# A change to a kernel

A Trainium2 kernel in raw Bass. Each change is traced through the code before it is run; then its result is given, and at the end why.

## The inputs

From the reference program:

~~~python
D_MODEL = 1024
BATCH = 1
SEQ = 256
DEPTH = 2
CHUNK = 64
N_MIXERS = 2
DA_HEADS = 8
DA_HEAD_DIM = 64
DA_V_DIM = 2 * DA_HEAD_DIM
DA_PROJ = 3 * DA_HEADS * 2 * DA_HEAD_DIM
Q_BLOCK = 128
GLA_HEADS = 4
GLA_KEY_WIDTH = D_MODEL // 2
GLA_VAL_WIDTH = D_MODEL
GLA_DK = GLA_KEY_WIDTH // GLA_HEADS
GLA_DV = GLA_VAL_WIDTH // GLA_HEADS
GLA_PROJ = 2 * GLA_KEY_WIDTH + 2 * GLA_VAL_WIDTH
GLA_GATE_RANK = 16
GLA_TAU = 16.0
FFN_DIM = 2816
N_EXPERTS = 8
TOP_K = 2
EXPERT_DIM = 3584
EXPERT_BLOCK = 256
NORM_EPS = 1e-6
kernel_name = "hybrid_diffattn_gla_moe_adaln_encoder"
_drawn_inputs = setup_inputs
def setup_inputs(seed: int = 0) -> dict:
    key = jax.random.key(seed)
    ks = iter(jax.random.split(key, 40))
    n_a = (DEPTH + 1) // 2
    n_b = DEPTH // 2
    D = D_MODEL
    def nrm(shape, scale):
        return jax.random.normal(next(ks), shape, jnp.float32) * scale
    def gain(shape):
        return 1.0 + nrm(shape, 0.05)
    return {
        "x": nrm((BATCH, SEQ, D), 1.0),
        "c": nrm((BATCH, D), 1.0),
        "ada_w": nrm((DEPTH, D, 6 * D), D ** -0.5),
        "ada_b": nrm((DEPTH, 6 * D), 0.02),
        "norm1_g": gain((DEPTH, D)),
        "norm2_g": gain((DEPTH, D)),
        "da_w_in": nrm((n_a, D, DA_PROJ), D ** -0.5),
        "da_q_gain": gain((n_a, 2, DA_HEAD_DIM)),
        "da_k_gain": gain((n_a, 2, DA_HEAD_DIM)),
        "da_lam_q1": nrm((n_a, DA_HEAD_DIM), 0.1),
        "da_lam_k1": nrm((n_a, DA_HEAD_DIM), 0.1),
        "da_lam_q2": nrm((n_a, DA_HEAD_DIM), 0.1),
        "da_lam_k2": nrm((n_a, DA_HEAD_DIM), 0.1),
        "da_subln_g": gain((n_a, DA_V_DIM)),
        "da_w_out": nrm((n_a, DA_HEADS * DA_V_DIM, D), (DA_HEADS * DA_V_DIM) ** -0.5),
        "gla_w_in": nrm((n_b, D, GLA_PROJ), D ** -0.5),
        "gla_w_a1": nrm((n_b, D, GLA_GATE_RANK), D ** -0.5),
        "gla_w_a2": nrm((n_b, GLA_GATE_RANK, GLA_KEY_WIDTH), GLA_GATE_RANK ** -0.5),
        "gla_b_a": nrm((n_b, GLA_KEY_WIDTH), 0.1),
        "gla_out_g": gain((n_b, GLA_DV)),
        "gla_w_out": nrm((n_b, GLA_VAL_WIDTH, D), GLA_VAL_WIDTH ** -0.5),
        "ffn_w1": nrm((n_a, D, FFN_DIM), D ** -0.5),
        "ffn_w3": nrm((n_a, D, FFN_DIM), D ** -0.5),
        "ffn_w2": nrm((n_a, FFN_DIM, D), FFN_DIM ** -0.5),
        "moe_router": nrm((n_b, D, N_EXPERTS), D ** -0.5),
        "moe_w1": nrm((n_b, N_EXPERTS, D, EXPERT_DIM), D ** -0.5),
        "moe_w3": nrm((n_b, N_EXPERTS, D, EXPERT_DIM), D ** -0.5),
        "moe_w2": nrm((n_b, N_EXPERTS, EXPERT_DIM, D), EXPERT_DIM ** -0.5),
    }
def setup_inputs(seed=0):
    import zlib
    import numpy as np
    out = dict(_drawn_inputs(seed))
    spreads = {}
    factors = {'da_k_gain': 3.006, 'da_lam_q1': 6.995, 'da_lam_k1': 8.0}
    for name, (base, spread) in spreads.items():
        noise = np.random.default_rng([zlib.crc32(name.encode()), seed]).standard_normal(out[name].shape)
        drawn = base * np.exp(spread * noise) if base else spread * noise
        out[name] = __import__('jax').numpy.asarray(drawn.astype(out[name].dtype))
    for name, factor in factors.items():
        out[name] = (out[name] * factor).astype(out[name].dtype)
    return out
~~~

## The kernel

This version passes the check below. Parts that the changes do not touch are left out, as marked.

~~~python
import math
from contextlib import ExitStack
import concourse.bass as bass
from concourse import mybir
ALU = mybir.AluOpType
ACT = mybir.ActivationFunctionType
AX_X = mybir.AxisListType.X
F32 = mybir.dt.float32
F32R = mybir.dt.float32r
I32 = mybir.dt.int32
P = 128
D = 1024
S = 256
TT = S // P
KT = D // P
CHUNK = 64
EPS = 1e-6
H = 8
DH = 64
LAMBDA_INIT = 0.8 - 0.6 * math.exp(-0.3 * 0)
GH = 4
DV = D // GH
NC = S // CHUNK
GLA_RANK = 16
GLA_TAU = 16.0
FFN = 2816
FT = FFN // P
NE = 8
EF = 3584
FW = 512
FPC = FW // P
ECW = [1024, 1024, 1024, 512]
ECH = len(ECW)
EHALF = EF // FW
NCH = (FFN + FW - 1) // FW
HIDDEN = -1e30
SLOTS = 6
SLOT = KT * FW
SUB = 1024
PPC = SLOT // SUB
PIECES = 5
OVER = 3
AHEAD = PIECES - 1
# ... lines 44 to 59 left out
def parts_of(c):
    return ECW[c] // FW
def stream_of_expert():
    order = []
    for c in range(ECH):
        order += [(what, c, part) for what in ("w1", "w3") for part in range(parts_of(c))]
        if c:
            order += [("w2", c - 1, part) for part in range(parts_of(c - 1))]
    return order + [("w2", ECH - 1, part) for part in range(parts_of(ECH - 1))]
def build(nc, t):
    order = stream_before_experts()
    index = {key: i for i, key in enumerate(order)}
    PRE = len(order)
    eorder = stream_of_expert()
    PER = len(eorder)
    EQ = PER * PPC
# ... lines 76 to 83 left out
    FQ = len(fpieces)
# ... lines 85 to 87 left out
    TURN_AT = {g_last["w3", c] + 2: c for c in range(ECH)}
    SPREAD_AT = 5
    PT_AT = g_last["w3", 0] + 5
    GAIN_AT = g_last["w3", 1] + 5
    GATHER_AT = g_last["w3", ECH - 1] + 5
    proj_rank = {k: i + 1 for i, k in enumerate([k for k in order if k[0][:-1] in ("in", "out")])}
    ada_rank = {k: i + 1 for i, k in enumerate([k for k in order if k[0].startswith("ada")])}
    ROOT = {"norm0": 0, "qk": 1, "sub": 9, "norm1": 13, "norm2": 14, "gla": 15, "norm3": 19}
    with ExitStack() as ctx:
        def sb(name, shape, dt=F32):
            return ctx.enter_context(nc.sbuf_tensor(name, shape, dt))
        def sem(name):
            return ctx.enter_context(nc.semaphore(name))
        with ExitStack() as of_mixers:
            def sb_mixer(name, shape):
                return of_mixers.enter_context(nc.sbuf_tensor(name, shape, F32))
            V = sb_mixer("V", [P, TT, D])
# ... lines 105 to 123 left out
        NPAR = 8 + 16 + 16 + 96 + 5
# ... lines 125 to 132 left out
        eps = sb("eps", [P, 4])
        gq = sb("gq", [P, 8])
        rstd = sb("rstd", [P, KT, S])
        work = sb("work", [P, 2, 2048])
        small = sb("small", [P, 2, 16])
# ... lines 138 to 145 left out
        with ExitStack() as of_trunk:
            xT = of_trunk.enter_context(nc.sbuf_tensor("xT", [P, KT, S], F32))
            sq = of_trunk.enter_context(nc.sbuf_tensor("sq", [P, KT, S], F32))
        h_lo = sb("h_lo", [P, TT, D], F32R)
        h_hi = sb("h_hi", [P, TT, D], F32R)
        SUB_BANKS = (6, 0, 1, 2)
        psum = [ctx.enter_context(nc.psum_tensor(f"bank{i}", [P, 512], F32)) for i in range(8)]
# ... lines 153 to 168 left out
        s_root = sem("s_root")
# ... lines 170 to 186 left out
        s_oss = sem("s_oss")
        s_on = sem("s_on")
# ... lines 189 to 254 left out
        s_chain = sem("s_chain")
        s_achain = sem("s_achain")
# ... lines 257 to 266 left out
        def att(h):
            w = work[:, h % 2, :]
            return {"t1": w[:, 0:512].rearrange("p (m s) -> p m s", m=2),
                    "t0": w[:, 512:768].rearrange("p (m s) -> p m s", m=2),
                    "d1": w[:, 768:1024], "d0": w[:, 1024:1152], "pt": w[:, 1152:1536]}
# ... lines 272 to 291 left out
        before, lower_e = work[:, 1, 0:P], work[:, 1, P:P + NE * NE].rearrange("p (e o) -> p e o", e=NE)
# ... lines 293 to 297 left out
        def slot(i, n=SLOT):
            return ring[:, i % SLOTS, 0:n]
        def chunk_in(w, c0, n):
            return w[:, c0:c0 + n].rearrange("(k p) n -> p k n", p=P)
        def ffn_width(f):
            return min(FW, FFN - f * FW)
        def source(key):
# ... lines 305 to 316 left out
            if kind == "w2":
                return t["ffn_w2"][0][i * FW:i * FW + n, :].rearrange("(k p) n -> p k n", p=P), n // P, D
            return chunk_in(t["ffn_" + kind][0], i * FW, n), KT, n
        def slot_view(i, k, n):
            return ring[:, i % SLOTS, 0:k * n].rearrange("p (k n) -> p k n", k=k)
        def expert_source(e, i):
            what, c, part = eorder[i]
            own = slice(e, e + 1) if isinstance(e, int) else bass.ds(e, 1)
            if what == "w2":
                w = t["moe_w2"].rearrange("e (s k p) n -> s e p k n", p=P, k=FPC)
                return w[2 * c + part, own, :, :, :].rearrange("o p k n -> p (o k) n"), FPC, D
            n, c0 = ECW[c], 1024 * c
            if n == 1024:
                w = t["moe_" + what].rearrange("e (h k p) n -> e h p k n", p=P, k=FPC)
                return w[own, part, :, :, c0:c0 + n].rearrange("o p k n -> p (o k) n"), FPC, n
            w = t["moe_" + what].rearrange("e (k p) n -> e p k n", p=P)
            return w[own, :, :, c0:c0 + n].rearrange("o p k n -> p (o k) n"), KT, n
        def raw_tile(q):
            kind, f, j = fpieces[q]
            if kind == "w2":
                return slot_view(index[kind, f], ffn_width(f) // P, D)[:, j:j + 1, :]
            return slot_view(index[kind, f], KT, ffn_width(f))[:, :, j * P:(j + 1) * P]
        def split_tile(w, q):
            k = 1 if fpieces[q][0] == "w2" else KT
            return w[:, q % PIECES, :].rearrange("p (k n) -> p k n", k=k)
        def ring_slot(m, i):
            return PRE + m * PER + i
        def raw_piece(m, q):
            i, p = divmod(q, PPC)
            return ring[:, ring_slot(m, i) % SLOTS, p * SUB:(p + 1) * SUB]
        def piece_no(m, q):
            return FQ + m * EQ + q
        def wait_landed(eng, i):
            eng.wait_ge(landed[i % SLOTS], 16 * (i // SLOTS + 1))
        block = ctx.enter_context(nc.Block())
        @block.sync
        def _(sp):
# ... lines 354 to 360 left out
            def wait_used(key):
                kind, f = key
                if kind.startswith("ada"):
                    sp.wait_ge(ada_used, ada_rank[key])
                elif kind in ("w1", "w3", "w2"):
                    sp.wait_ge(lo_done, fpiece[kind, f, ffn_width(f) // P - 1] + 1)
                else:
                    sp.wait_ge(s_fill, 2 * proj_rank[key])
            def load(i, key):
                if i >= SLOTS:
                    wait_used(order[i - SLOTS])
                src, k, n = source(key)
                sp.dma_start(slot_view(i, k, n), src).then_inc(landed[i % SLOTS], 16)
            for i, key in enumerate(order):
                load(i, key)
# ... lines 376 to 381 left out
            for m in range(NE):
                for i in range(PER):
# ... lines 384 to 386 left out
                    else:
                        sp.wait_ge(slot_left, at - SLOTS - PRE + 1)
                    src, k, n = expert_source(m, i)
                    sp.dma_start(slot_view(at, k, n), src).then_inc(landed[at % SLOTS], 16)
            sp.wait_ge(s_fin, 1)
            for tt in range(TT):
# ... lines 393 to 395 left out
        def _(pool):
            n = [0]
            def link(ins):
                n[0] += 1
                ins.then_inc(s_gchain, 1)
                pool.wait_ge(s_gchain, n[0])
# ... lines 402 to 414 left out
            for j, width in enumerate((D, DH, P, DV)):
                last = nc.gpsimd.memset(eps[:, j:j + 1], width * EPS)
            last.then_inc(s_const, 1)
            pool.wait_ge(s_gn, 8)
# ... lines 419 to 424 left out
            for m in range(1, NE):
                for n in range(4):
                    tt, half = divmod(n, 2)
                    dst = x_acc[:, tt, half * 512:(half + 1) * 512]
                    pool.wait_ge(s_scb, 4 * (m - 1) + n + 1)
                    nc.gpsimd.tensor_tensor(dst, dst, scattered[:, n % 2, :], ALU.add).then_inc(s_add, 1)
        @block.tensor
        def _(pe):
# ... lines 433 to 444 left out
            def turn_third(l, third):
                n = 6 * l + third
                pe.wait_ge(ada_used, 2 * n + 2)
                if n:
                    pe.wait_ge(s_mod, n)
                for j in range(8):
                    last = nc.tensor.transpose(psum[6 + j // 4][:, (j % 4) * P:(j % 4 + 1) * P],
                                               ada_acc[:, n % 2, j * P:(j + 1) * P], ident[:])
                last.then_inc(s_modp, 1)
            def norm_sums(n, tiles=range(KT)):
                for k in tiles:
                    pe.wait_ge(s_sq, 8 * n + k + 1)
                    last = mm(psum[6][:, 0:S], ones[:], sq[:, k, :], start=(k == 0), stop=(k == KT - 1))
                if k == KT - 1:
                    last.then_inc(s_ssq, 1)
            def half_project(key, ready, token_major, g):
                i = index[key]
                w = slot_view(i, KT, FW)
                wait_landed(pe, i)
                src, signal, base = ready
                f = fill[0]
                if f >= 4:
                    pe.wait_ge(s_evac, f - 3)
                if token_major:
                    for k in range(KT):
                        pe.wait_ge(signal, base + k + 1)
                        last = mm(psum[f % 4][:, :], src[:, k, g * P:(g + 1) * P], w[:, k, :],
                                  start=(k == 0), stop=(k == KT - 1))
                else:
                    for j in range(2):
                        for k in range(KT):
                            pe.wait_ge(signal, base + k + 1)
                            m = 2 * g + j
                            last = mm(psum[f % 4][:, j * S:(j + 1) * S], w[:, k, m * P:(m + 1) * P], src[:, k, :],
                                      start=(k == 0), stop=(k == KT - 1))
                last.then_inc(s_fill, 1)
                fill[0] += 1
            def project(key, ready, token_major):
                for g in range(2):
                    half_project(key, ready, token_major, g)
            def qk_sums(f):
                pe.wait_ge(s_qsq, f + 1)
                if f >= 2:
                    pe.wait_ge(s_root, ROOT["qk"] + f - 1)
                mm(psum[4 + f % 2][:, :], halves[:], sq[:, 2 * (f % 4):2 * (f % 4) + 2, :],
                   start=True, stop=True).then_inc(s_qss, 1)
            norm_sums(0)
            pe.wait_ge(s_par, 1)
            pe.wait_ge(s_root, ROOT["norm0"] + 1)
            turn_third(0, 0)
            turn_third(0, 1)
# ... lines 496 to 503 left out
            def scores(h):
                if h >= 2:
                    pe.wait_ge(s_mx, h - 1)
                for m in range(2):
                    q = bufA[m * DH:(m + 1) * DH, h, :]
                    k = bufB[m * DH:(m + 1) * DH, h, :]
                    mm(psum[2 * (h % 2) + m][:, 0:S], q[:, P:S], k, start=True, stop=True)
                    last = mm(psum[2 * (h % 2) + m][:, S:S + P], q[:, 0:P], k[:, 0:P], start=True, stop=True)
                last.then_inc(s_sc, 1)
            def turn_map(h):
                a = att(h)
                pe.wait_ge(s_pd, h + 1)
                if h >= 1:
                    pe.wait_ge(s_pte, h)
                nc.tensor.transpose(psum[4][:, 0:P], a["d0"], ident[:])
                nc.tensor.transpose(psum[4][:, P:2 * P], a["d1"][:, 0:P], ident[:])
                nc.tensor.transpose(psum[4][:, 2 * P:3 * P], a["d1"][:, P:S], ident[:]).then_inc(s_pt, 1)
            def attend(h):
                a = att(h)
                pe.wait_ge(s_pte, h + 1)
                if h >= 1:
                    pe.wait_ge(s_oe, h)
                mm(psum[5][:, 0:S], V[:, 0, h * P:(h + 1) * P], a["pt"][:, 0:S], start=True, stop=False)
                mm(psum[5][:, P:S], V[:, 1, h * P:(h + 1) * P], a["pt"][:, S:S + P], start=False,
                   stop=True).then_inc(s_o, 1)
            def head_sums(g):
                pe.wait_ge(s_oe, 2 * g + 2)
                mm(psum[SUB_BANKS[g]][:, :], ones[:], sq[:, 2 * g:2 * g + 2, :], start=True, stop=True).then_inc(s_oss, 1)
            pe.wait_ge(s_qn, 8)
            pe.wait_ge(s_evac, 12)
            scores(0)
            scores(1)
            for h in range(H):
                if h + 2 < H:
                    scores(h + 2)
                turn_map(h)
                attend(h)
                if h == H - 2:
                    pe.wait_ge(s_mx, H)
                    for g in range(3):
                        head_sums(g)
            head_sums(3)
            pe.sem_inc(w_free, PIECES)
            project(("out0", 0), (oT, s_on, 0), False)
            half_project(("out0", 1), (oT, s_on, 0), False, 0)
            norm_sums(1, range(0, 2))
            half_project(("out0", 1), (oT, s_on, 0), False, 1)
            norm_sums(1, range(2, KT))
            pe.wait_ge(s_evac, 16)
            def hidden(what, f, j):
                q = fpiece[what, f, j]
                o = 0 if what == "w1" else S
                g = f * FPC + j
                if o == 0 and g >= 2:
                    pe.wait_ge(s_prod, g - 1)
                pe.wait_ge(lo_done, q + 1)
# ... lines 560 to 634 left out
            def chunk_state(c):
                r0, tt = (c % 2) * CHUNK, c // 2
                if c:
                    pe.wait_ge(s_st, c)
                else:
                    pe.wait_ge(s_ame, 1)
                for g in range(GH):
                    last = mm(psum[4 + g // 2][:, (g % 2) * DV:(g % 2 + 1) * DV], kdt[r0:r0 + CHUNK, g * TT + tt, :],
                              V[r0:r0 + CHUNK, tt, g * DV:(g + 1) * DV], start=True, stop=True)
                last.then_inc(s_kv, 1)
# ... lines 645 to 651 left out
            def head_out_sums(g):
                pe.wait_ge(s_goe, g + 1)
                if g == 2:
                    pe.wait_ge(s_mod, 12)
                for v in range(2):
                    last = mm(psum[4 + g][:, 0:S], ones[:], rstd[:, 2 * g + v, :],
                              start=(v == 0), stop=(v == 1))
                last.then_inc(s_gss, 1)
# ... lines 660 to 688 left out
            pe.wait_ge(s_evac, 32)
            def tokens_first(n, src, bank, done):
                tt, half = divmod(n, 2)
                for k in range(4):
                    last = nc.tensor.transpose(psum[bank][:, k * P:(k + 1) * P],
                                               src[:, half * 4 + k, tt * P:(tt + 1) * P], ident[:])
                last.then_inc(done, 1)
            for n in range(4):
# ... lines 697 to 709 left out
            def gather(m):
                pe.wait_ge(s_P, m + 1)
                for h, banks in ((h_hi, (0, 1)), (h_lo, (6, 7))):
                    for g, bank in enumerate(banks):
                        for k in range(4):
                            own = slice((4 * g + k) * P, (4 * g + k + 1) * P)
                            for tt in range(TT):
                                last = mm(psum[bank][:, k * P:(k + 1) * P], h[:, tt, own], Pm[:, tt, :],
                                          start=(tt == 0), stop=(tt == TT - 1))
                    last.then_inc(s_gt, 1)
            def spread(m):
                pe.wait_ge(s_eye, m)
                for n in range(4):
                    tt, half = divmod(n, 2)
                    to, own = PmT[:, tt * P:(tt + 1) * P], slice(half * 512, (half + 1) * 512)
                    mm(psum[2 + n][:, :], to, hg_1[0][:, (m - 1) % 2, own], start=True, stop=False)
                    mm(psum[2 + n][:, :], to, hg_1[1][:, (m - 1) % 2, own], start=False, stop=True).then_inc(s_sct, 1)
            def slots_turned(m):
                pe.wait_ge(s_gs, m + 1)
                for tt in range(TT):
                    nc.tensor.transpose(psum[7][:, tt * P:(tt + 1) * P], Pm[:, tt, :].bitcast(F32), ident[:])
                for tt in range(TT):
                    last = mm(psum[7][:, S:S + 1], Pm[:, tt, :].bitcast(F32), gsel[:, tt:tt + 1],
                              start=(tt == 0), stop=(tt == TT - 1))
                last.then_inc(s_gg, 1)
            def expert(m):
                for q in range(EQ):
                    i, p = divmod(q, PPC)
                    what, c, part = eorder[i]
                    Q = piece_no(m, q)
# ... lines 740 to 819 left out
        def _(act):
            A = nc.scalar.activation
            n_link = [0]
            def link(ins):
                n_link[0] += 1
                ins.then_inc(s_achain, 1)
                act.wait_ge(s_achain, n_link[0])
            def rows(dst, r0, src, n):
                act.dma_start(dst[r0:r0 + n, :], src).then_inc(s_small, 16)
            rows(row_a, 0, t["c"].rearrange("o (k p) -> (o k) p", p=P), 8)
            rows(row_a, 8, t["norm1_g"].rearrange("l (k p) -> (l k) p", p=P), 16)
# ... lines 831 to 835 left out
            act.wait_ge(s_lam, 1)
            A(lam[:, 2:4], lam[:, 0:2], ACT.Exp).then_inc(s_lame, 1)
            def squares(n):
                if n == 0:
                    act.wait_ge(s_constv, 1)
                for k in range(KT):
                    act.wait_ge(s_x, 8 * n + k + 1)
                    A(sq[:, k, :], xT[:, k, :], ACT.Square).then_inc(s_sq, 1)
            tiles_done = [0]
            def split_up_to(q_end):
                while tiles_done[0] <= min(q_end, FQ - 1):
                    q = tiles_done[0]
                    kind, f, j = fpieces[q]
                    wait_landed(act, index[kind, f])
                    act.wait_ge(w_free, q + 1)
                    A(split_tile(w_hi, q), raw_tile(q), ACT.Copy).then_inc(hi_done, 1)
                    tiles_done[0] += 1
            def shift(n):
                l, second = divmod(n, 2)
                c = 24 if second else 0
                act.wait_ge(s_mod, 6 * l + (4 if second else 1))
                for k in range(KT):
                    act.wait_ge(s_hp, 8 * n + k + 1)
                    if n == 1:
                        A(hg_hi[:, k, :], sq[:, k, :], ACT.Identity, bias=mod[:, l, c + k:c + k + 1]).then_inc(s_nr, 1)
                    else:
                        A(hT[:, k, :], hT[:, k, :], ACT.Identity, bias=mod[:, l, c + k:c + k + 1]).then_inc(s_h, 1)
            def evac(f, dst, func=ACT.Copy):
                act.wait_ge(s_fill, f + 1)
                A(dst, psum[f % 4][:, :], func).then_inc(s_evac, 1)
            def root(dst, src, kind):
                A(dst, src, ACT.Sqrt, bias=eps[:, kind:kind + 1]).then_inc(s_root, 1)
            def load_sqrt_table():
                link(A(small[:, 0, 14:15], eps[:, 0:1], ACT.Sqrt))
            def norm_root(n):
                act.wait_ge(s_ssq, n + 1)
                root(rstd[:, 0, :], psum[6][:, 0:S], 0)
            def qk_root(f):
                act.wait_ge(s_qss, f + 1)
                if f >= 2:
                    act.wait_ge(s_qn, f - 1)
                root(rstd[:, 2 * (f % 2) + 2:2 * (f % 2) + 4, :], psum[4 + f % 2][:, :], 1)
            for b in range(4):
                act.wait_ge(s_xt, b + 1)
                A(xT[:, 2 * b:2 * b + 2, :], psum[b][:, :], ACT.Copy).then_inc(s_x, 2)
            act.wait_ge(s_const, 1)
# ... lines 882 to 897 left out
                if f == 9:
                    qk_root(6)
                    qk_root(7)
            def exponentials(h):
                a = att(h)
                act.wait_ge(s_mx, h + 1)
                nm = small[:, h % 2, :]
                for m in range(2):
                    A(a["t1"][:, m, :], a["t1"][:, m, :], ACT.Exp, bias=nm[:, m:m + 1], accum_out=nm[:, 4 + m:5 + m])
                    last = A(a["t0"][:, m, :], a["t0"][:, m, :], ACT.Exp, bias=nm[:, 2 + m:3 + m],
                             accum_out=nm[:, 6 + m:7 + m])
                last.then_inc(s_ex, 1)
            def head_rstd():
                for g in range(4):
                    act.wait_ge(s_oss, g + 1)
                    A(rstd[:, 2 * g:2 * g + 2, :], psum[SUB_BANKS[g]][:, :], ACT.Ln, bias=eps[:, 2:3]).then_inc(s_achain, 1)
                n_link[0] += 4
                act.wait_ge(s_achain, n_link[0])
                for g in range(4):
                    A(rstd[:, 2 * g:2 * g + 2, :], rstd[:, 2 * g:2 * g + 2, :], ACT.Exp, scale=-0.5).then_inc(s_root, 1)
            def head_out(h):
                act.wait_ge(s_o, h + 1)
                if h == 0:
                    act.wait_ge(s_qss, 8)
                A(sq[:, h, :], psum[5][:, 0:S], ACT.Square)
                A(oT[:, h, :], psum[5][:, 0:S], ACT.Copy).then_inc(s_oe, 1)
            exponentials(0)
            for h in range(H):
                if h + 1 < H:
                    exponentials(h + 1)
                act.wait_ge(s_pt, h + 1)
                A(att(h)["pt"], psum[4][:, 0:3 * P], ACT.Copy).then_inc(s_pte, 1)
                head_out(h)
            head_rstd()
            split_up_to(AHEAD)
            load_sqrt_table()
            squares(1)
            norm_root(1)
            shift(1)
            for q, (what, f, j) in enumerate(fpieces):
                split_up_to(q + AHEAD)
                if what == "w3":
                    g = f * FPC + j
                    act.wait_ge(w_free, PIECES + q + 1)
                    if g >= 4:
                        act.wait_ge(s_prod, g - 3)
                    A(silu_f[:, g % 4, :], psum[4 + g % 2][:, 0:S], ACT.Silu).then_inc(s_silu, 1)
                    act.wait_ge(s_prod, g + 1)
                    o = j % 2 * S
                    A(hid_hi[:, f % 2, j // 2, o:o + S], prod_f[:, g % 4, :], ACT.Copy).then_inc(s_hidh, 1)
            load_sqrt_table()
            squares(2)
            norm_root(2)
            shift(2)
            act.wait_ge(s_a1, 1)
            A(a1T, psum[4][0:GLA_RANK, 0:S], ACT.Copy).then_inc(s_a1e, 1)
            for f in (16, 17):
                evac(f, bufA[:, 2 * (f - 16):2 * (f - 16) + 2, :])
            act.wait_ge(s_zb, 2)
            link(A(le, le, ACT.Exp, scale=-1.0))
            A(le, le, ACT.Ln, bias=ones[:, 0:1]).then_inc(s_ln, 1)
            for f in (18, 19):
                evac(f, bufA[:, 2 * (f - 16):2 * (f - 16) + 2, :])
            act.wait_ge(s_b, 1)
            for g in range(2):
                A(bT[:, 2 * g:2 * g + 2, :], psum[4 + g][:, :], ACT.Copy)
                A(eb[:, 2 * g:2 * g + 2, :], psum[4 + g][:, :], ACT.Exp)
                A(ei[:, 2 * g:2 * g + 2, :], psum[4 + g][:, :], ACT.Exp, scale=-1.0).then_inc(s_be, 1)
            act.wait_ge(s_dd, 1)
            A(dd[:, :, :], dd[:, :, :], ACT.Exp).then_inc(s_ed, 1)
            for f in (20, 21):
                evac(f, V[:, f % 2, 0:512])
# ... lines 970 to 978 left out
            def head_out_root(g):
                act.wait_ge(s_gss, g + 1)
                root(bufA[:, g, :], psum[4 + g][:, 0:S], 3)
            for g in range(GH):
                act.wait_ge(s_go, g + 1)
                A(rstd[:, 2 * g:2 * g + 2, :], psum[g][:, :], ACT.Square)
                A(oT[:, 2 * g:2 * g + 2, :], psum[g][:, :], ACT.Copy).then_inc(s_goe, 1)
                if g:
                    head_out_root(g - 1)
            head_out_root(GH - 1)
            def split_to(Q_end, m_end):
                while tiles_done[0] <= min(Q_end, piece_no(m_end, EQ - 1)):
                    Q = tiles_done[0]
                    m, q = divmod(Q - FQ, EQ)
                    if q % PPC == 0:
                        wait_landed(act, ring_slot(m, q // PPC))
                    act.wait_ge(w_free, Q + 1)
                    A(w_hi[:, Q % PIECES, :], raw_piece(m, q), ACT.Copy).then_inc(hi_done, 1)
                    tiles_done[0] += 1
# ... lines 998 to 1010 left out
            act.wait_ge(s_lgm, 1)
            A(rt[:, 4, :], rt[:, 3, :], ACT.Exp).then_inc(s_rexp, 1)
            link(A(small[:, 1, 15:16], ones[:, 0:1], ACT.Silu))
            def gathered(m):
                act.wait_ge(s_gt, 2 * m + 1)
                for g in range(2):
                    last = A(hg_1[0][:, m % 2, g * 512:(g + 1) * 512], psum[g][:, :], ACT.Copy)
                last.then_inc(s_gh, 1)
            def take_spread(m, n):
                act.wait_ge(s_sct, 4 * (m - 1) + n + 1)
                if 4 * (m - 1) + n - 1 > 0:
                    act.wait_ge(s_add, 4 * (m - 1) + n - 1)
                A(scattered[:, n % 2, :], psum[2 + n][:, :], ACT.Copy).then_inc(s_scb, 1)
            def high_out(m):
                act.wait_ge(s_yt, m + 1)
                act.wait_ge(s_gge, m + 1)
                for half in range(2):
                    own = slice(half * 512, (half + 1) * 512)
                    last = A(hg_1[0][:, m % 2, own], y_raw[:, own], ACT.Copy, scale=gcol[:, 0:1])
                last.then_inc(s_yh, 1)
            def load_over(e, m, i):
                at = ring_slot(m, i)
                act.wait_ge(slot_left, at - SLOTS - PRE + 1)
                src, k, n = expert_source(e, i)
                act.dma_start(slot_view(at, k, n), src).then_inc(landed[at % SLOTS], 16)
            def expert(m, over=None):
                m_end = max(m, NE - 1)
# ... lines 1038 to 1097 left out
        def _(dve):
            v = nc.vector
            n_link = [0]
            def link(ins):
                n_link[0] += 1
                ins.then_inc(s_chain, 1)
                dve.wait_ge(s_chain, n_link[0])
            dve.wait_ge(s_tp, 1)
            v.tensor_copy(par[:, 0:88], psum[7][:, 0:88])
# ... lines 1107 to 1131 left out
            def ada_steps(count):
                for _ in range(count):
                    chunk, k = divmod(ada_done[0], KT)
                    key = ada_order[chunk]
                    n = chunk // 2
                    w = slot_view(index[key], KT, FW)
                    acc = ada_acc[:, n % 2, (chunk % 2) * FW:(chunk % 2 + 1) * FW]
                    if k == 0:
                        wait_landed(dve, index[key])
                        if n >= 2:
                            dve.wait_ge(s_modp, n - 1)
                        v.tensor_scalar(acc, w[:, 0, :], c_act[:, 0:1], None, ALU.mult).then_inc(s_ada, 1)
                    else:
                        dve.wait_ge(s_ada, chunk * (KT - 1) + k)
                        step = v.scalar_tensor_tensor(acc, w[:, k, :], c_act[:, k:k + 1], acc, ALU.mult, ALU.add)
                        if k == KT - 1:
                            step.then_inc(ada_used, 1)
                        else:
                            step.then_inc(s_ada, 1)
                    ada_done[0] += 1
            def mod_third(l, third):
                dve.wait_ge(s_modp, 6 * l + third + 1)
                m = mod[:, l, 8 * third:8 * third + 8]
                for half in range(2):
                    last = v.tensor_reduce(m[:, 4 * half:4 * half + 4],
                                           psum[6 + half][:, :].rearrange("p (j c) -> p j c", j=4), AX_X, ALU.add)
                link(last)
                v.tensor_tensor(m, m, par[:, AB + 48 * l + 8 * third:AB + 48 * l + 8 * third + 8],
                                ALU.add).then_inc(s_mod, 1)
            def gains(n):
                l, second = divmod(n, 2)
                dve.wait_ge(s_mod, 6 * l + (5 if second else 2))
                c = 32 if second else 8
                g = (N2 if second else N1) + 8 * l
                link(v.scalar_tensor_tensor(cols[:, n, :], mod[:, l, c:c + 8], 1.0, par[:, g:g + 8], ALU.add, ALU.mult))
                link(v.tensor_scalar(cols[:, n, :], cols[:, n, :], math.sqrt(D), None, ALU.mult))
            def invert_root(n):
                dve.wait_ge(s_root, ROOT[f"norm{n}"] + 1)
                link(v.reciprocal(rstd[:, 0, :], rstd[:, 0, :]))
            def normalise(n):
                r = rstd[:, 0, :]
                if n == 3:
                    dve.wait_ge(s_fill, 8 * (n + 1))
                if n == 2:
                    dve.wait_ge(w_free, PIECES + FQ)
                for k in range(KT):
                    v.scalar_tensor_tensor((sq if n == 1 else hT)[:, k, :], xT[:, k, :], cols[:, n, k:k + 1], r, ALU.mult,
                                           ALU.mult).then_inc(s_hp, 1)
            ada_steps(2 * KT)
            invert_root(0)
            ada_steps(KT)
            mod_third(0, 0)
            ada_steps(KT)
            mod_third(0, 1)
            gains(0)
            normalise(0)
            ada_steps(2 * KT)
            for f in range(8):
                dve.wait_ge(s_root, ROOT["qk"] + f + 1)
                dve.wait_ge(s_evac, f + 1)
                dst = (bufA if f < 4 else bufB)[:, 2 * (f % 4):2 * (f % 4) + 2, :]
                r = rstd[:, 2 * (f % 2) + 2:2 * (f % 2) + 4, :]
                link(v.reciprocal(r, r))
                v.scalar_tensor_tensor(dst, dst, gq[:, f // 4:f // 4 + 1], r, ALU.mult, ALU.mult).then_inc(s_qn, 1)
                if f == 3:
                    mod_third(0, 2)
                if f == 7:
                    mod_third(0, 3)
                if f % 2 == 1:
                    ada_steps(KT)
            def biased(h):
                a = att(h)
                slope = 2.0 ** (-8.0 * (h + 1) / H)
                nm = small[:, h % 2, :]
                dve.wait_ge(s_sc, h + 1)
                if h >= 2:
# ... lines 1208 to 1216 left out
            def differ(h):
                a = att(h)
                nm = small[:, h % 2, :]
                dve.wait_ge(s_ex, h + 1)
                if h >= 2:
                    dve.wait_ge(s_pt, h - 1)
                link(v.reciprocal(nm[:, 8:12], nm[:, 4:8]))
                v.tensor_scalar(nm[:, 12:13], nm[:, 9:10], lam[:, 0:1], None, ALU.mult)
                v.tensor_scalar(nm[:, 13:14], nm[:, 11:12], lam[:, 0:1], None, ALU.mult)
# ... lines 1226 to 1230 left out
            def head_norm(g):
                dve.wait_ge(s_root, ROOT["sub"] + g + 1)
                r = rstd[:, 2 * g:2 * g + 2, :]
                v.scalar_tensor_tensor(oT[:, 2 * g:2 * g + 2, :], oT[:, 2 * g:2 * g + 2, :], gq[:, 2:3], r,
                                       ALU.mult, ALU.mult).then_inc(s_on, 2)
# ... lines 1236 to 1246 left out
            def split_up_to(q_end):
                while tiles_done[0] <= min(q_end, FQ - 1):
                    q = tiles_done[0]
                    dve.wait_ge(hi_done, q + 1)
                    v.tensor_tensor(split_tile(w_lo, q), raw_tile(q), split_tile(w_hi, q).bitcast(F32),
                                    ALU.subtract).then_inc(lo_done, 1)
                    tiles_done[0] += 1
            def residual(l, f0):
                dve.wait_ge(s_mod, 6 * l + 3)
                for g in range(4):
                    f = f0 + g
                    dve.wait_ge(s_fill, f + 1)
                    for j in range(2):
                        m = 2 * g + j
                        last = v.scalar_tensor_tensor(xT[:, m, :], psum[f % 4][:, j * S:(j + 1) * S],
                                                      mod[:, l, 16 + m:17 + m], xT[:, m, :], ALU.mult, ALU.add)
                        if j == 0:
                            last.then_inc(s_x, 1)
                    last.then_inc(s_evac, 1)
                    dve.wait_ge(s_evac, f + 1)
                    dve.sem_inc(s_x, 1)
            residual(0, 12)
            gains(1)
            split_up_to(0)
            invert_root(1)
            normalise(1)
            for k in range(KT):
                dve.wait_ge(s_nr, k + 1)
                v.scalar_tensor_tensor(hg_lo[:, k, :], sq[:, k, :], mod[:, 0, 24 + k:25 + k],
                                       hg_hi[:, k, :].bitcast(F32), ALU.add, ALU.subtract).then_inc(s_h, 1)
            for q, (what, f, j) in enumerate(fpieces):
                split_up_to(q + AHEAD)
                if what == "w3":
                    g = f * FPC + j
                    o = j % 2 * S
                    dve.wait_ge(s_silu, g + 1)
                    v.tensor_tensor(prod_f[:, g % 4, :], silu_f[:, g % 4, :], psum[4 + g % 2][:, S:2 * S],
# ... lines 1284 to 1288 left out
                if what == "w2" and f < NCH - 1:
                    ada_steps(3 if f == NCH - 2 else 2)
                if what == "w2" and (what, f, j + 1) not in fpiece and f < NCH - 1:
                    mod_third(*((0, 5) if f == 0 else (1, f - 1)))
            for m in range(KT):
                if m < 6:
                    dve.wait_ge(s_y, m // 2 + 1)
                else:
                    dve.wait_ge(w_free, PIECES + FQ)
                v.scalar_tensor_tensor(xT[:, m, :], psum[m // 2][:, (m % 2) * S:(m % 2 + 1) * S],
                                       mod[:, 0, 40 + m:41 + m], xT[:, m, :], ALU.mult, ALU.add).then_inc(s_x, 1)
            gains(2)
            invert_root(2)
            normalise(2)
            mod_third(1, 4)
            ada_steps(KT)
            dve.wait_ge(s_late, 64)
            for tt in range(TT):
                dve.wait_ge(s_z, tt + 1)
                link(v.tensor_tensor(lz[:, tt, :], psum[4 + tt][:, :], ba_row[:, :], ALU.add))
                v.scalar_tensor_tensor(le[:, tt, :], lz[:, tt, :], -1.0, lz[:, tt, :], ALU.mult, ALU.max).then_inc(s_zb, 1)
            dve.wait_ge(s_ln, 1)
            v.scalar_tensor_tensor(la, lz, 0.0, le, ALU.min, ALU.subtract).then_inc(s_la, 1)
            ada_steps(KT)
            dve.wait_ge(s_be, 2)
# ... lines 1314 to 1339 left out
                                                      eb[:, g, (c + 1) * CHUNK - 1:(c + 1) * CHUNK], kv,
                                                      ALU.mult, ALU.add)
                last.then_inc(s_st, 1)
                dve.wait_ge(s_st, c + 1)
            dve.wait_ge(s_evac, 28)
            for g in range(GH):
                dve.wait_ge(s_goe, g + 1)
                for w in range(2):
                    o = oT[:, 2 * g + w, :]
                    last = v.scalar_tensor_tensor(o, o, gq[:, 3 + w:4 + w], bufB[:, 2 * g + w, :], ALU.mult, ALU.mult)
                r = bufA[:, g:g + 1, :]
                dve.wait_ge(s_root, ROOT["gla"] + g + 1)
                n_link[0] += 2
                last.then_inc(s_chain, 1)
                v.reciprocal(r, r).then_inc(s_chain, 1)
                dve.wait_ge(s_chain, n_link[0])
                o = oT[:, 2 * g:2 * g + 2, :]
                v.tensor_tensor(o, o, r.to_broadcast([P, 2, S]), ALU.mult).then_inc(s_gn, 2)
            residual(1, 28)
            gains(3)
            invert_root(3)
            normalise(3)
            r3 = [rt[:, j, :].rearrange("p (t e) -> p t e", t=TT) for j in range(9)]
            sel, tmp, ex, lg = r3[0], r3[3], r3[4], r3[5]
            mx = rt[:, 6, :]
            dve.wait_ge(s_tables, 1)
            dve.wait_ge(s_lg, 1)
            link(v.tensor_copy(lg, psum[4][:, 0:TT * NE].rearrange("p (t e) -> p t e", t=TT)))
            for tt in range(TT):
                mine = rt[:, 5, tt * NE:(tt + 1) * NE].rearrange("p (e o) -> p e o", o=1).to_broadcast([P, NE, NE])
                other = rt[:, 5, tt * NE:(tt + 1) * NE].rearrange("p (o e) -> p o e", o=1).to_broadcast([P, NE, NE])
                link(v.tensor_tensor(cmp_a[:, tt], other, mine, ALU.is_gt))
                link(v.tensor_tensor(cmp_b[:, tt], other, mine, ALU.is_equal))
# ... lines 1373 to 1397 left out
            def dispatch(m, e):
                own = slice(e, e + 1) if isinstance(e, int) else bass.ds(e, 1)
                for tt in range(TT):
                    last = v.tensor_scalar(Pm[:, tt, :], slot_no[:], posx[:, int(m >= NE), tt, own], None, ALU.is_equal)
                last.then_inc(s_P, 1)
            def gates_of(e):
                own = slice(e, e + 1) if isinstance(e, int) else bass.ds(e, 1)
                v.tensor_copy(gsel[:, :], gate[:, :, own].rearrange("p t o -> p (t o)")).then_inc(s_gs, 1)
            dispatch(0, 0)
            link(v.tensor_reduce(mx[:, 2:4], ex, AX_X, ALU.add))
            link(v.reciprocal(mx[:, 4:6], mx[:, 2:4]))
            for tt in range(TT):
                link(v.tensor_scalar(gate[:, tt, :], ex[:, tt, :], mx[:, 4 + tt:5 + tt], None, ALU.mult))
            gates_of(0)
            def gains_apart():
                for k in range(KT):
                    last = v.tensor_scalar(diag[:, k, :], ident[:], mod[:, 1, 40 + k:41 + k], None, ALU.mult)
                last.then_inc(s_dg, 1)
# ... lines 1416 to 1429 left out
            def split_to(Q_end, m_end):
                while tiles_done[0] <= min(Q_end, piece_no(m_end, EQ - 1)):
                    Q = tiles_done[0]
                    m, q = divmod(Q - FQ, EQ)
                    dve.wait_ge(hi_done, Q + 1)
                    v.tensor_tensor(w_lo[:, Q % PIECES, :], raw_piece(m, q), w_hi[:, Q % PIECES, :].bitcast(F32),
                                    ALU.subtract).then_inc(lo_done, 1)
                    tiles_done[0] += 1
            def gathered(m):
                dve.wait_ge(s_gt, 2 * m + 2)
                for g in range(2):
                    last = v.tensor_copy(hg_1[1][:, m % 2, g * 512:(g + 1) * 512], psum[6 + g][:, :])
                last.then_inc(s_gl, 1)
            def raw_out(m):
                dve.wait_ge(w_free, PIECES + piece_no(m, EQ))
                for half in range(2):
                    own = slice(half * 512, (half + 1) * 512)
                    last = v.tensor_tensor(y_raw[:, own], psum[2 + half][:, :], g2bc[:, own], ALU.mult)
                last.then_inc(s_yt, 1)
            def low_out(m):
                dve.wait_ge(s_yh, m + 1)
                for half in range(2):
                    own = slice(half * 512, (half + 1) * 512)
                    last = v.scalar_tensor_tensor(hg_1[1][:, m % 2, own], y_raw[:, own], gcol[:, 0:1],
                                                  hg_1[0][:, m % 2, own].bitcast(F32), ALU.mult, ALU.subtract)
                last.then_inc(s_eye, 1)
            def expert(m, over=None):
# ... lines 1457 to 1491 left out
                if m >= NE - 1:
# ... lines 1493 to 1496 left out
                    for n in range(4):
                        tt, half = divmod(n, 2)
                        dve.wait_ge(s_sct, 4 * m + n + 1)
                        dst = x_acc[:, tt, half * 512:(half + 1) * 512]
                        v.tensor_tensor(dst, dst, psum[2 + n][:, :], ALU.add).then_inc(s_scb, 1)
                    dve.wait_ge(s_scb, 4 * (m + 1))
            split_to(piece_no(0, 1), NE - 1)
# ... lines 1504 to 1517 left out
INPUTS = ["x", "c", "ada_w", "ada_b", "norm1_g", "norm2_g", "da_w_in", "da_q_gain", "da_k_gain", "da_lam_q1",
# ... lines 1519 to 1521 left out
def kernel(**inputs):
# ... lines 1523 to 1527 left out
    for name in INPUTS:
# ... lines 1529 to 1532 left out
        t[name] = nc.dram_tensor(f"in_{name}", a.shape, mybir.dt.from_np(a.dtype), kind="ExternalInput").ap()
    t["out"] = nc.dram_tensor("out_x", (1, S, D), F32, kind="ExternalOutput").ap()
# ... lines 1535 to 1538 left out
~~~

## The check

Each version is built for the chip and then run in the instruction-level simulator with its race detector on. The run must end, and the outputs must be finite and agree with the reference within bounds. A version can fail by a data race, a semaphore race, a deadlock, NaN or inf, wrong values, a read of memory that it has not written, or a refusal by the build. The simulator fills memory that was never written with NaN and refuses most reads of bytes that still belong to an earlier tile.

## Change 1, to the kernel above

~~~diff
--- before.py
+++ after.py
@@ -544,6 +544,7 @@
                         head_sums(g)
             head_sums(3)
             pe.sem_inc(w_free, PIECES)
+            pe.wait_ge(s_root, ROOT["sub"] + 4)
             project(("out0", 0), (oT, s_on, 0), False)
             half_project(("out0", 1), (oT, s_on, 0), False, 0)
             norm_sums(1, range(0, 2))
@@ -864,9 +865,9 @@
                 act.wait_ge(s_fill, f + 1)
                 A(dst, psum[f % 4][:, :], func).then_inc(s_evac, 1)
             def root(dst, src, kind):
-                A(dst, src, ACT.Sqrt, bias=eps[:, kind:kind + 1]).then_inc(s_root, 1)
-            def load_sqrt_table():
-                link(A(small[:, 0, 14:15], eps[:, 0:1], ACT.Sqrt))
+                A(dst, src, ACT.Abs_reciprocal_sqrt, bias=eps[:, kind:kind + 1]).then_inc(s_root, 1)
+            def load_root_table():
+                link(A(small[:, 0, 14:15], eps[:, 0:1], ACT.Abs_reciprocal_sqrt))
             def norm_root(n):
                 act.wait_ge(s_ssq, n + 1)
                 root(rstd[:, 0, :], psum[6][:, 0:S], 0)
@@ -907,14 +908,10 @@
                     last = A(a["t0"][:, m, :], a["t0"][:, m, :], ACT.Exp, bias=nm[:, 2 + m:3 + m],
                              accum_out=nm[:, 6 + m:7 + m])
                 last.then_inc(s_ex, 1)
-            def head_rstd():
+            def head_roots():
                 for g in range(4):
                     act.wait_ge(s_oss, g + 1)
-                    A(rstd[:, 2 * g:2 * g + 2, :], psum[SUB_BANKS[g]][:, :], ACT.Ln, bias=eps[:, 2:3]).then_inc(s_achain, 1)
-                n_link[0] += 4
-                act.wait_ge(s_achain, n_link[0])
-                for g in range(4):
-                    A(rstd[:, 2 * g:2 * g + 2, :], rstd[:, 2 * g:2 * g + 2, :], ACT.Exp, scale=-0.5).then_inc(s_root, 1)
+                    root(rstd[:, 2 * g:2 * g + 2, :], psum[SUB_BANKS[g]][:, :], 2)
             def head_out(h):
                 act.wait_ge(s_o, h + 1)
                 if h == 0:
@@ -928,9 +925,8 @@
                 act.wait_ge(s_pt, h + 1)
                 A(att(h)["pt"], psum[4][:, 0:3 * P], ACT.Copy).then_inc(s_pte, 1)
                 head_out(h)
-            head_rstd()
+            head_roots()
             split_up_to(AHEAD)
-            load_sqrt_table()
             squares(1)
             norm_root(1)
             shift(1)
@@ -945,7 +941,7 @@
                     act.wait_ge(s_prod, g + 1)
                     o = j % 2 * S
                     A(hid_hi[:, f % 2, j // 2, o:o + S], prod_f[:, g % 4, :], ACT.Copy).then_inc(s_hidh, 1)
-            load_sqrt_table()
+            load_root_table()
             squares(2)
             norm_root(2)
             shift(2)
@@ -1165,11 +1161,9 @@
                 g = (N2 if second else N1) + 8 * l
                 link(v.scalar_tensor_tensor(cols[:, n, :], mod[:, l, c:c + 8], 1.0, par[:, g:g + 8], ALU.add, ALU.mult))
                 link(v.tensor_scalar(cols[:, n, :], cols[:, n, :], math.sqrt(D), None, ALU.mult))
-            def invert_root(n):
-                dve.wait_ge(s_root, ROOT[f"norm{n}"] + 1)
-                link(v.reciprocal(rstd[:, 0, :], rstd[:, 0, :]))
             def normalise(n):
                 r = rstd[:, 0, :]
+                dve.wait_ge(s_root, ROOT[f"norm{n}"] + 1)
                 if n == 3:
                     dve.wait_ge(s_fill, 8 * (n + 1))
                 if n == 2:
@@ -1178,7 +1172,6 @@
                     v.scalar_tensor_tensor((sq if n == 1 else hT)[:, k, :], xT[:, k, :], cols[:, n, k:k + 1], r, ALU.mult,
                                            ALU.mult).then_inc(s_hp, 1)
             ada_steps(2 * KT)
-            invert_root(0)
             ada_steps(KT)
             mod_third(0, 0)
             ada_steps(KT)
@@ -1191,7 +1184,6 @@
                 dve.wait_ge(s_evac, f + 1)
                 dst = (bufA if f < 4 else bufB)[:, 2 * (f % 4):2 * (f % 4) + 2, :]
                 r = rstd[:, 2 * (f % 2) + 2:2 * (f % 2) + 4, :]
-                link(v.reciprocal(r, r))
                 v.scalar_tensor_tensor(dst, dst, gq[:, f // 4:f // 4 + 1], r, ALU.mult, ALU.mult).then_inc(s_qn, 1)
                 if f == 3:
                     mod_third(0, 2)
@@ -1268,7 +1260,6 @@
             residual(0, 12)
             gains(1)
             split_up_to(0)
-            invert_root(1)
             normalise(1)
             for k in range(KT):
                 dve.wait_ge(s_nr, k + 1)
@@ -1298,7 +1289,6 @@
                 v.scalar_tensor_tensor(xT[:, m, :], psum[m // 2][:, (m % 2) * S:(m % 2 + 1) * S],
                                        mod[:, 0, 40 + m:41 + m], xT[:, m, :], ALU.mult, ALU.add).then_inc(s_x, 1)
             gains(2)
-            invert_root(2)
             normalise(2)
             mod_third(1, 4)
             ada_steps(KT)
@@ -1349,15 +1339,11 @@
                     last = v.scalar_tensor_tensor(o, o, gq[:, 3 + w:4 + w], bufB[:, 2 * g + w, :], ALU.mult, ALU.mult)
                 r = bufA[:, g:g + 1, :]
                 dve.wait_ge(s_root, ROOT["gla"] + g + 1)
-                n_link[0] += 2
-                last.then_inc(s_chain, 1)
-                v.reciprocal(r, r).then_inc(s_chain, 1)
-                dve.wait_ge(s_chain, n_link[0])
+                link(last)
                 o = oT[:, 2 * g:2 * g + 2, :]
                 v.tensor_tensor(o, o, r.to_broadcast([P, 2, S]), ALU.mult).then_inc(s_gn, 2)
             residual(1, 28)
             gains(3)
-            invert_root(3)
             normalise(3)
             r3 = [rt[:, j, :].rearrange("p (t e) -> p t e", t=TT) for j in range(9)]
             sel, tmp, ex, lg = r3[0], r3[3], r3[4], r3[5]
~~~

### Trace

1. The diff, hunk by hunk.
- PE: adds `pe.wait_ge(s_root, ROOT["sub"] + 4)` between `pe.sem_inc(w_free, PIECES)` and `project(("out0", 0), ...)`.
- ACT `root`: `ACT.Sqrt` becomes `ACT.Abs_reciprocal_sqrt`. `load_sqrt_table` is renamed `load_root_table`; it writes `small[:, 0, 14:15]`.
- ACT `head_rstd` (Ln, chain wait, Exp) becomes `head_roots`: four `root` calls from banks 6, 0, 1, 2 into `rstd`.
- ACT call sites: the first table load goes, the second is renamed.
- DVE: `invert_root` is removed, and its `s_root` wait moves into `normalise`.
- DVE qk loop: `link(v.reciprocal(r, r))` goes.
- DVE GLA loop: the reciprocal of `bufA[:, g]` goes, and the chain count drops from 2 to 1 per g.

2. Values. The old qk, norm and GLA paths gave 1/sqrt(sum + eps column) by Sqrt then reciprocal; the new function gives the same in one step. Every kind must lose its reciprocal exactly once. Norm (kind 0): `invert_root(0..3)` all go. Qk (kind 1): the reciprocal goes. GLA (kind 3): `v.reciprocal(r, r)` goes. Sub (kind 2): the old form was Ln with `bias=eps[:, 2:3]`, then Exp with scale -0.5, already an inverse root, and `head_norm` multiplies by it without a reciprocal. No double inversion and no missing one. The arguments are sums of squares plus a positive eps, so abs changes nothing and zero is excluded.

3. Is the function legal? The Trainium skill warns of accuracy issues for `Rsqrt` and `Reciprocal` on ScalarE; it does not say anything of `Abs_reciprocal_sqrt`. Operands keep their form: PSUM fp32 in, SBUF fp32 out, a `[P,1]` bias. Whether the enum and simulator carry the name, and how finely, stays a residual risk, with the top-2 routing as the most sensitive consumer. `load_root_table` takes `eps[:, 0:1]` = 1024e-6, which is positive.

4. `s_root` count. norm0 gives 1; qk gives 2 to 9; `head_roots` gives 10 to 13; norm1 gives 14; norm2 15; GLA 16 to 19; norm3 20. These match `ROOT` = 0, 1, 9, 13, 14, 15, 19 plus one. All increments come from ACT in program order.

5. Can out0 overwrite a bank that ACT has not read? Previously all four Ln reads completed (chain wait) before the first Exp raised `s_root` to 10. Now `s_root` = 10 follows the bank 6 read alone; `head_norm(0)` then raises `s_on` by 2, and `project` at f = 12 would write bank 0 while `head_roots` g = 1 could still read it. The added PE wait needs `s_root` >= 13, which comes only after the reads of banks 6, 0, 1 and 2. Fills 12, 13, 14 use banks 0, 1, 2 and come after it. Fill 15 uses bank 3, last read for head 7 and covered by `pe.wait_ge(s_mx, H)`. `norm_sums(1)` writes bank 6, also after the wait. Closed by `pe.wait_ge(s_root, ROOT["sub"] + 4)`.

6. Does that wait deadlock? ACT reaches 13 after `s_oss` = 1, 2, 3, 4. `head_sums(0..2)` are issued at h = 6 and `head_sums(3)` before the wait. `head_sums(3)` needs `s_oe` >= 8, from `head_out(7)`, which ACT issues before `head_roots`. `head_roots` waits for nothing else. No cycle.

7. What did the removed ACT chain waits also order? The next ACT instructions are `split_up_to(AHEAD)`, writing `w_hi`. Its gate is `w_free`, raised by a PE sequencer increment that is not a completion signal. ACT passes it only after `act.wait_ge(s_oss, 4)` in g = 3, so the earlier PE reads are complete, as before. ScalarE is strict FIFO by the Trainium skill's PSUM page. The pieces read no `rstd`. `squares(1)` waits `s_x` >= 9, itself downstream of out0. The old chain protected the Ln-to-Exp read-after-write on `rstd`; that pair no longer exists.

8. Chain counts. ACT drops four `s_achain` increments together with `n_link[0] += 4`, and the removed load used `link`, so count and waits fall together. DVE drops linked reciprocals, which again changes both sides. In GLA, `link(last)` attaches one increment to the w = 1 product and waits. The w = 0 product precedes it; as before it carries no own signal, and VectorE is strict FIFO, so the later completion covers it. No other printed engine waits on either chain.

9. `rstd[:, 0, :]` in `normalise`. n = 0: the wait for 1 now stands after `gains(0)`. Between the old place and the new one stand `ada_steps` and `mod_third(0, 0)`, `(0, 1)`. Does `mod_third` need the old wait, since bank 6 also held the norm sums? It waits `s_modp`, and PE executes `pe.wait_ge(s_root, ROOT["norm0"] + 1)` before `turn_third(0, 0)`; closed. n = 1: wait for 14, and the root follows `s_ssq` = 2, so PE has finished reading `sq` before `normalise(1)` overwrites it. n = 2: wait for 15 and then `w_free`; `xT` written by DVE reaches the root through `s_x`, `s_sq`, `s_ssq`. n = 3: wait for 20 and then `s_fill` 32. `cols` is linked inside `gains` in every case.

10. Qk loop. f = 0: `s_root` >= 2, reads `rstd[2:4]`. f = 1: `rstd[4:6]`. f = 2: ACT first waits `s_qn` >= 1 before rewriting `rstd[2:4]`. f = 7: DVE waits 9, and ACT waited `s_qn` >= 6. `dst` is guarded by `s_evac` >= f + 1. Did the removed link cover the DVE-written `gq`? The lines writing `gq` are left out, but `gains(0)` has two linked waits after them on the same in-order queue, so `gq` has landed.

11. `head_roots` write-after-read on `rstd`. Slices 2 to 5 were last read in the qk loop; PE waited `s_qn` >= 8 before scores, long before `s_oss`. Slice 0 was last read in `normalise(0)`, before that. `head_norm(g)` waits `s_root` >= 10 + g and reads only its own slices. Later `norm_root(1)` rewrites slice 0 only after `s_ssq` >= 2, downstream of `s_on`.

12. GLA. ACT writes `bufA[:, g, :]` from bank 4 + g; DVE waits `ROOT["gla"] + g + 1` = 16 to 19, waits the chain, then multiplies. Both operands are complete: `r` by `s_root`, `oT` by the chain.

13. Leftover names. Both printed calls of `load_sqrt_table`, and all four of `invert_root`, are handled. ACT lines 882 to 897 and 970 to 978 are left out and unseen.

14. Weighing. No fault was found in ordering, counts or arithmetic. The riskiest new access is out0's write of banks 0 to 2 against the interleaved root reads, closed by `pe.wait_ge(s_root, ROOT["sub"] + 4)`. What remains is the builder's acceptance and the precision of the new function. The forecast is a pass.

Verdict before the run: it passes the check (chance of passing: 88 in 100).

### Result

The version passed the check.

## Why change 1 passed

A near version failed with a data race:

~~~text
PsumBankConflict: PSUM bank conflict (core 0): PE WRITE(bank0) and the earlier Activation READ(bank0) both use PSUM bank 0, partitions 0-31, and nothing orders them: the earlier instruction is Activation instruction #114 and engine PE is only synchronized with Activation instructions through #113.
Prior Instruction I-11616 : ACT Activation wait:S[s_oss]>=2 out=[dt.float32@rstd_set+512:[[2048, 128], [1, 512]]] in=[dt.float32@bank0_set:[[512, 128], [1, 512]], dt.float32@eps_set+2:[[4, 128], [1, 1]], 1, 0] func=ActivationFunctionType.Abs_reciprocal_sqrt  update:S[s_root]++1
[cut]
~~~

From that version to this one:

~~~diff
--- before.py
+++ after.py
@@ -545,4 +545,5 @@
             head_sums(3)
             pe.sem_inc(w_free, PIECES)
+            pe.wait_ge(s_root, ROOT["sub"] + 4)
             project(("out0", 0), (oT, s_on, 0), False)
             half_project(("out0", 1), (oT, s_on, 0), False, 0)
~~~

The most fragile place is `head_roots`. The old form read all four `SUB_BANKS` with Ln, waited on `s_achain`, and only then raised `s_root`, so `s_root` = 10 meant that banks 6, 0, 1 and 2 were all read. Now each `root` call raises `s_root` after its own read. At 10 only bank 6 is read, yet `head_norm(0)` may raise `s_on` to 2 and `project(("out0", 0), ...)` may start fill 12 in `psum[0]`.

The near version lacked only `pe.wait_ge(s_root, ROOT["sub"] + 4)`. Its message names that pair: a PE write of bank0 against Activation #114, `wait:S[s_oss]>=2`, output `rstd_set+512`. That is g = 1, since 2 slices of 256 are 512 elements. PE was synchronized only through #113, likely the g = 0 root.

With the line, PE waits for 13, which ACT reaches after its four reads, so fills 12 to 14 and `norm_sums(1)` come after them. The wait cannot hang: `head_sums(3)` is issued before it.

The rule is stated by the message. The Trainium skill adds that a PE write and a ScalarE read on one bank and quadrant at once raise `PSUM_COLLISION`. The arithmetic holds because every Sqrt lost its DVE reciprocal, and the sub path already produced an inverse root.

The trace in hindsight. The forecast was right. Step 5 decided it: it found that `s_root` = 10 now follows the bank 6 read alone, named bank 0 and g = 1 as the exposed pair, and closed it with the added PE wait. The near version's message confirms that pair. Step 6's count of `s_oe` >= 8 recounts correctly. Step 10 rested on left-out lines for the write of `gq`, and step 13 left unseen ACT lines open; the run shows no fault there. The doubt in step 3, whether `Abs_reciprocal_sqrt` is accepted and fine enough, is settled for the build, the simulator and these inputs only. Its accuracy on the chip is not run.

To carry over. When a two-pass read of several PSUM banks is fused into one pass that signals per bank, check whether the first signal used to imply that all banks were read, and whether a writer reached through it can reuse a bank still unread.
